# A change to a kernel

A Trainium2 kernel in Tile. Each change is traced through the code before it is run; then its result is given, and at the end why.

## The inputs

From the reference program:

~~~python
D_MODEL = 1024
BATCH = 1
SEQ = 1024
DEPTH = 1
HEAD_DIM = 64
DIL_PAIRS = ((128, 1), (512, 4), (2048, 16))
N_DIL_GROUPS = len(DIL_PAIRS)
HEADS_PER_DIL_GROUP = 4
N_DIL_HEADS = N_DIL_GROUPS * HEADS_PER_DIL_GROUP
DIL_WIDTH = N_DIL_HEADS * HEAD_DIM
DIL_OUT_WIDTH = HEADS_PER_DIL_GROUP * HEAD_DIM
N_FOX_HEADS = 8
FOX_WIDTH = N_FOX_HEADS * HEAD_DIM
FOX_BLOCK = 128
N_BRANCHES = 2
D_FF = -(-8 * D_MODEL // (3 * 256)) * 256
RMS_EPS = 1e-6
NEG_INF = -1e30
ATTN_SCALE = HEAD_DIM ** -0.5
IN_COLS = 3 * DIL_WIDTH + 3 * FOX_WIDTH + N_FOX_HEADS + N_BRANCHES * D_MODEL
kernel_name = 'hybrid_dilated_fox_gated_block'
_drawn_inputs = setup_inputs
def setup_inputs(seed: int = 0) -> dict:
    key = jax.random.key(seed)
    ks = jax.random.split(key, 13)
    f32 = jnp.float32
    def dense(k, shape, fan_in, gain=1.0):
        return jax.random.normal(k, shape, f32) * (gain * fan_in ** -0.5)
    return {
        'x': jax.random.normal(ks[0], (BATCH, SEQ, D_MODEL), f32),
        'norm_mix_g': 1.0 + 0.01 * jax.random.normal(ks[1], (DEPTH, D_MODEL), f32),
        'w_in': dense(ks[2], (DEPTH, D_MODEL, IN_COLS), D_MODEL),
        'b_fgt': jax.random.uniform(ks[3], (DEPTH, N_FOX_HEADS), f32, 1.0, 4.0),
        'b_gate': 0.01 * jax.random.normal(ks[4], (DEPTH, N_BRANCHES * D_MODEL), f32),
        'w_dil_out': dense(ks[5], (DEPTH, DIL_OUT_WIDTH, D_MODEL), DIL_OUT_WIDTH),
        'w_fox_out': dense(ks[6], (DEPTH, FOX_WIDTH, D_MODEL), FOX_WIDTH),
        'w_out': dense(ks[7], (DEPTH, D_MODEL, D_MODEL), D_MODEL),
        'norm_ffn_g': 1.0 + 0.01 * jax.random.normal(ks[8], (DEPTH, D_MODEL), f32),
        'w_ffn_in': dense(ks[9], (DEPTH, D_MODEL, 2 * D_FF), D_MODEL),
        'w_ffn_down': dense(ks[10], (DEPTH, D_FF, D_MODEL), D_FF),
        'norm_final_g': 1.0 + 0.01 * jax.random.normal(ks[11], (D_MODEL,), f32),
    }
def setup_inputs(seed=0):
    import zlib
    import numpy as np
    out = dict(_drawn_inputs(seed))
    spreads = {}
    factors = {'norm_mix_g': 8.0, 'b_gate': 30.178, 'norm_ffn_g': 34.111, 'norm_final_g': 31.996}
    for name, (base, spread) in spreads.items():
        noise = np.random.default_rng([zlib.crc32(name.encode()), seed]).standard_normal(out[name].shape)
        drawn = base * np.exp(spread * noise) if base else spread * noise
        out[name] = __import__('jax').numpy.asarray(drawn.astype(out[name].dtype))
    for name, factor in factors.items():
        out[name] = (out[name] * factor).astype(out[name].dtype)
    return out
~~~

## The kernel

This version passes the check below. Parts that the changes do not touch are left out, as marked.

~~~python
from contextlib import ExitStack
import concourse.bass as bass
import concourse.tile as tile
from concourse import bass_isa, mybir
from concourse.masks import make_identity
from concourse._compat import with_exitstack
F32 = mybir.dt.float32
F32R = mybir.dt.float32r
I32 = mybir.dt.int32
AF = mybir.ActivationFunctionType
ALU = mybir.AluOpType
PSUM = bass.MemoryType.PSUM
P = 128
D = 1024
S = 1024
KT = D // P
NT = S // P
HALF = 512
DH = 64
SCALE = DH ** -0.5
EPS = 1e-6
DIL_W = 768
FOX_W = 512
FOX0 = 3 * DIL_W
# ... lines 25 to 28 left out
NEG = -1e30
BIG = 1e33
SLOPES = [2.0 ** (-8.0 * k / 12.0) for k in range(1, 13)]
class Pair:
    def __init__(self, hi, lo):
        self.hi, self.lo = hi, lo
    def __getitem__(self, idx):
        return Pair(self.hi[idx], self.lo[idx])
# ... lines 37 to 53 left out
):
# ... lines 55 to 57 left out
    def pool_of(name, bufs, side="left"):
        return tc.tile_pool(name=name, bufs=bufs, side=side, reuse_waits="tile")
    wpool = ctx.enter_context(tc.tile_pool(name="wpool", bufs=2))
    cpool = ctx.enter_context(tc.tile_pool(name="cpool", bufs=1))
    small = ctx.enter_context(tc.tile_pool(name="small", bufs=4))
    right = ctx.enter_context(tc.tile_pool(name="right", bufs=1, side="right")).tile([P, 88], F32, name="right")
# ... lines 64 to 68 left out
    dpool = ctx.enter_context(tc.tile_pool(name="dpool", bufs=1, space=bass.MemoryType.DRAM))
    o_dram = dpool.tile([6, P, S], F32, name="o_dram")
    uid = [0]
    def nm(s):
        uid[0] += 1
        return f"{s}_{uid[0]}"
    def pd():
        return psd.tile([P, HALF], F32, tag="d", name=nm("pd"))
    def split(hi, lo, src):
        nc.scalar.activation(out=hi, in_=src, func=AF.Copy)
        return nc.vector.tensor_tensor(out=lo, in0=src, in1=hi.bitcast(F32), op=ALU.subtract)
    def mm3(psum, w, m, start, stop):
        nc.tensor.matmul(psum, w.hi, m.hi, start=start, stop=False)
        nc.tensor.matmul(psum, w.hi, m.lo, start=False, stop=False)
        last_mm[0] = nc.tensor.matmul(psum, w.lo, m.hi, start=False, stop=stop)
    last_mm = [None]
    last_w = [None]
    def load_w(src, kt, n, tag="w", bufs=2, pool=None, chunk=None, rpool=None, rbufs=2, shared=0, between=None):
        pool = pool or wpool
        row = -(-n // P) * P
        hi = pool.tile([P, kt, row], F32R, tag=tag + "h", name=nm("wh"), bufs=bufs)
        lo = pool.tile([P, kt, row], F32R, tag=tag + "l", name=nm("wl"), bufs=bufs)
        chunk = chunk or n
        for c0 in range(0, n, chunk):
            cs = slice(c0, min(n, c0 + chunk))
            own = rpool and c0 >= shared
            raw = (rpool if own else wpool).tile([P, kt, cs.stop - c0], F32, tag="wr", name=nm("wr"),
                                                 bufs=rbufs if own else 2)
# ... lines 97 to 104 left out
    ones = cpool.tile([P, P], F32, name="ones")
# ... lines 106 to 130 left out
    def norm_transpose(xt, gain, hT, col, pool, by_sqrt, bufs=2):
# ... lines 132 to 137 left out
        for k0 in range(0, KT, 4):
# ... lines 139 to 162 left out
    hT_all = Pair(hT_t[:, 0], hT_t[:, 1])
    hT = [hT_all[:, :, hh * HALF:(hh + 1) * HALF] for hh in range(2)]
    g_dram = dpool.tile([2 * KT, P, S], F32, name="g_dram")
    fqk_dram = dpool.tile([2, 4, 2, P, S], F32, name="fqk_dram")
    vf_dram = dpool.tile([NT, P, FOX_W], F32, name="vf_dram")
    dqk_dram = dpool.tile([2, 3, 2, P, S], F32, name="dqk_dram")
    vd_dram = dpool.tile([3, NT, P, 256], F32, name="vd_dram")
    STR = ((1, 4, 8), (1, 8, 8))
# ... lines 171 to 175 left out
    def ahead(pool, c0, dst, dl=1, sc=1.0):
# ... lines 177 to 182 left out
        for hh in range(2):
            st = pool.tile([P, dl, n], F32, tag="fst", name=nm("fst"), bufs=2)
            nc.scalar.activation(out=st[:], in_=view(pf[hh][:], dl), func=AF.Copy, scale=sc)
            nc.scalar.dma_start(out=residues(dst, dl, hh), in_=st[:])
    def dil_cols(u, g, a):
        return a * DIL_W + g * 256 + u * P
    TWOS = [[(0, g, a) for g in range(2)] for a in range(2)] + [[(0, 2, a), (1, 0, a)] for a in range(2)]
    TWOS.append([(1, g, 0) for g in (1, 2)])
    BESIDE = [(1, g, 1) for g in (1, 2)]
    B11, B21 = hT[0][:, :4], hT[0][:, 4:]
    B12, B22 = hT[1][:, :4], hT[1][:, 4:]
    def raw_w(src):
        t = wpool.tile([P, KT, P], F32, tag="wr", name=nm("wr"), bufs=2)
# ... lines 196 to 201 left out
    def left_side(pool, rg, ru, bufs):
        def pair(k, tag, bufs):
            return Pair(*[pool.tile([P, k, P], F32R, tag=tag + n, name=nm("w" + n), bufs=bufs) for n in "hl"])
        def fill(w, raw):
# ... lines 206 to 223 left out
    def projections(pool, T, c, dst, dls, sc, hl=False):
        T1, T2, T3, T4 = T
        def put(i, hh, op):
            st = pool.tile([P, dls[i], HALF // dls[i]], F32, tag="qo", name=nm("qo"), bufs=4)
            op(st[:], dls[i])
            if hl:
                flat = st[:].rearrange("p r i -> p (r i)")
                hi = pool.tile([P, HALF], F32R, tag="qh", name=nm("qh"), bufs=2)
                split(hi[:], flat, flat)
                d = dst[i][:, :, hh * HALF:(hh + 1) * HALF]
                nc.scalar.dma_start(out=d[0], in_=hi[:].bitcast(F32))
                nc.gpsimd.dma_start(out=d[1], in_=flat)
            else:
                nc.gpsimd.dma_start(out=residues(dst[i], dls[i], hh), in_=st[:])
        cc, v2, v3 = [pool.tile([P, HALF], F32, tag=n, name=nm(n), bufs=1) for n in ("cc", "v2", "v3")]
        A1, S12, S34, A22 = left_side(pool, *[raw_w(w_in[:, c0:c0 + P]) for c0 in c], 1)
        b1, b2, b3 = pd(), pd(), pd()
        def copy(out, bank, r=1):
            nc.scalar.activation(out=out, in_=view(bank[:], r), func=AF.Copy, scale=sc)
        def join(out, bank, other, r=1):
            p, q = view(bank[:], r), view(other[:], r)
            if sc == 1.0:
                nc.vector.tensor_tensor(out=out, in0=p, in1=q, op=ALU.add)
            else:
                nc.vector.scalar_tensor_tensor(out=out, in0=p, scalar=sc, in1=q, op0=ALU.mult, op1=ALU.add)
        flat = view(cc[:], 1), view(v2[:], 1), view(v3[:], 1)
        prod(b1, A1[:, :4], B11, True)
        copy(flat[0], b1)
        prod(b2, S12[:, 4:], T2, True)
        join(flat[1], b2, cc)
        prod(b1, A1[:, 4:], B21)
        put(0, 0, lambda o, r: copy(o, b1, r))
        prod(b2, S34[:, :4], T3)
        join(flat[2], b2, cc)
        prod(b3, S12[:, :4], T1, True)
        put(1, 1, lambda o, r: join(o, b3, v3, r))
        prod(b2, A22, T4)
        put(1, 0, lambda o, r: join(o, b2, cc, r))
        prod(b3, S34[:, 4:], B22)
        put(0, 1, lambda o, r: join(o, b3, v2, r))
# ... lines 264 to 267 left out
    half = [slice(0, 64), slice(64, 128)]
    def finish(pool, po, den, o):
        dn = pool.tile([P, HALF], F32, tag="den", name=nm("den"), bufs=1)
# ... lines 271 to 273 left out
        nc.vector.tensor_tensor(out=dn[:], in0=den[:], in1=rn[:], op=ALU.mult)
        nc.vector.scalar_tensor_tensor(out=dn[:], in0=dn[:], scalar=2.0, in1=rn[:],
                                       op0=ALU.subtract, op1=ALU.mult)
        nc.vector.scalar_tensor_tensor(out=o, in0=po[:], scalar=-1.0, in1=dn[:],
                                       op0=ALU.mult, op1=ALU.mult)
    def turns(ops):
        done = []
        for two in zip(*ops[::-1]):
            for o, a, b in two:
# ... lines 283 to 286 left out
                else:
                    with tc.issue_after(done[0].ins), tc.issue_after(done[1].ins):
                        mm()
    lf = cpool.tile([P, NT, 8], F32, name="lf")
    negc = cpool.tile([P, NT, 8], F32, name="negc")
    w0_ctx = pool_of("w0", 1, side="right")
    w0pool = w0_ctx.__enter__()
    def load_wv(w, cols):
        for c0, n, at in cols:
            raw = wpool.tile([P, KT, n], F32, tag="wr" if n == P else "wf", name=nm("wr"), bufs=2 if n == P else 1)
            nc.sync.dma_start(out=raw[:], in_=w_in[:, c0:c0 + n].rearrange("(k p) c -> p k c", p=P))
            last = split(w.hi[:, :, at:at + n], w.lo[:, :, at:at + n], raw[:])
        return last
    with pool_of("foxv", 2) as vpool:
        xts = []
        def load_x():
            i = len(xts)
            if i < NT:
                xts.append(vpool.tile([P, D], F32, tag="xt", name=nm("xt"), bufs=4))
                nc.sync.dma_start(out=xts[i][:], in_=x[i * P:(i + 1) * P, :])
        load_x()
        gain1 = load_gain(vpool, norm_mix_g)
        nc.gpsimd.memset(ones[:], 1.0)
        bg = cpool.tile([P, 16], F32, name="bg")
        bf = cpool.tile([P, 8], F32, name="bf")
        nc.gpsimd.dma_start(out=bf[0:1, :], in_=b_fgt[0:1, :])
        with nc.allow_non_contiguous_dma("per-partition gate bias"):
            nc.gpsimd.dma_start(out=bg[:], in_=b_gate[0].rearrange("(k p) -> p k", p=P))
        nc.gpsimd.partition_broadcast(bf[:], bf[0:1, :])
        wv = load_w(w_in[:, FOX0 + 2 * FOX_W:FGT0], KT, FOX_W, tag="wv", bufs=1, pool=vpool,
                    chunk=P, rpool=vpool, rbufs=3, shared=2 * P, between=load_x)
        def values(i):
            hh, c = divmod(i * P, HALF)
            st = vpool.tile([P, FOX_W], F32, tag="vst", name=nm("vst"), bufs=2)
            n = 256 if i < 2 else FOX_W
            for c0 in range(0, FOX_W, n):
                pv = pd()
                for k in range(KT):
                    mm3(pv[:, :n], hT[hh][:, k, c:c + P], wv[:, k, c0:c0 + n], k == 0, k == KT - 1)
                nc.vector.tensor_copy(st[:, c0:c0 + n], pv[:, :n])
            nc.gpsimd.dma_start(out=vf_dram[i], in_=st[:])
        for i in range(NT):
            load_x()
            hh, c = divmod(i * P, HALF)
            norm_transpose(xts[i][:], gain1, hT[hh], c, vpool, False)
            if i == NT - 3:
                w0 = Pair(*[w0pool.tile([P, KT, 264], F32R, name=nm("w0"), bufs=1) for _ in range(2)])
                load_wv(w0, [(2 * DIL_W, 128, 0), (2 * DIL_W + 128, 128, 128), (FGT0, 8, 256)])
# ... lines 335 to 479 stand in the diff
                pt = pd()
                kj = kx[e][:, j * P:(j + 1) * P]
                nc.tensor.matmul(pt[:, HALF - n:], kj, qx[e][:, qs], start=True, stop=False)
                nc.tensor.matmul(pt[:, HALF - n:], kj, ql[e][:, qs], start=False, stop=True)
                Lj = L[:, off[j]:off[j + 1]]
                c0 = HALF - width[j]
                nc.scalar.activation(out=Lj, in_=pt[:, c0:], func=AF.Identity,
                                     bias=negc[:, j, h:h + 1])
                if j >= 4 * b:
                    nc.gpsimd.affine_select(out=Lj[:, :P], in_=Lj[:, :P], compare_op=ALU.is_ge,
                                            fill=NEG, base=0, pattern=[[1, P]], channel_multiplier=-1)
                if j == 0:
                    if b == 0:
                        nc.vector.tensor_copy(Mx[:, :P], Lj[:, :P])
# ... lines 494 to 500 stand in the diff
            nj = 4 * b + 4
            runs = [(j, j + 2) for j in range(0, 4 * b, 2)] + [(j, j + 1) for j in range(4 * b, nj)]
            for j0, j1 in runs:
                Lr = L[:, off[j0]:off[j1]]
                n = j1 - j0
                c0 = HALF - width[j0]
                if n == 1:
                    nc.vector.tensor_tensor(out=Lr, in0=Lr, in1=Mx[:, c0:], op=ALU.subtract)
# ... lines 509 to 515 stand in the diff
                c0 = HALF - width[j]
                if j == 1 and c0:
                    nc.vector.tensor_copy(Mx[:, :c0], L[:, :c0])
                prev = L[:, c0:HALF] if j == 1 else Mx[:, c0:]
                nc.vector.tensor_tensor(out=Mx[:, c0:], in0=prev, in1=L[:, off[j]:off[j + 1]], op=ALU.add)
        def fox_values(pool, scs, pr, b):
            nj = 4 * b + 4
            for sc in scs:
                fox_exp(sc, b)
            po, den = pd(), pd()
# ... lines 526 to 550 stand in the diff
        for u, g, a in BESIDE:
            ahead(fpool, dil_cols(u, g, a), dqk_dram[u, g, a], STR[a][g], (SCALE, 1.0)[a])
        vd, last_pv = [None, None, None], [None]
# ... lines 554 to 570 stand in the diff
                pts = [pd(), pd()]
                ms = [P if j < NT - 1 else 64 for j in range(4 * jj, 4 * jj + 4)]
                turns([[(pts[e][:, i * P:i * P + m], rows(0, 1, e)[:, 0, j * P:(j + 1) * P],
                         rows(0, 0, e)[:, 0, j * P + b:j * P + 2 * m:2])
                        for i, (j, m) in enumerate(zip(range(4 * jj, NT), ms))] for e in range(2)])
                for e in range(2):
                    for a, m, w in ((0, 4, P),) if jj == 0 else ((0, 3, P), (3, 1, 64)):
                        nc.vector.scalar_tensor_tensor(
                            out=L0[e][:, 4 * jj + a:4 * jj + a + m, :w], scalar=-SLOPES[2 * u + e],
                            in0=R0[:, b:2 * w:2].unsqueeze(1).broadcast_to([P, m, w]),
                            in1=pts[e][:, a * P:a * P + m * w].rearrange("p (a c) -> p a c", a=m),
                            op0=ALU.mult, op1=ALU.add)
            pts = [pd(), pd()]
            turns([[(pts[e][:, i * P:(i + 1) * P], rows(2, 1, e)[:, b + 2 * i], rows(2, 0, e)[:, b + 2 * i])
                    for i in range(4)] for e in range(2)])
            for e in range(2):
                nc.vector.scalar_tensor_tensor(
                    out=L2[e][:], in0=R2[:].unsqueeze(1).broadcast_to([P, 4, P]), scalar=-SLOPES[8 + 2 * u + e],
                    in1=pts[e][:].rearrange("p (a c) -> p a c", a=4), op0=ALU.mult, op1=ALU.add)
            for r2 in range(2):
                r = b + 2 * r2
                pts = [pd(), pd()]
                turns([[(pts[e][:, kb * 256:kb * 256 + 256], rows(1, 1, e)[:, r + 4 * kb], rows(1, 0, e)[:, r])
                        for kb in range(2)] for e in range(2)])
                for e in range(2):
                    nc.vector.scalar_tensor_tensor(
                        out=L1[e][:, r2], in0=R1[:], scalar=-4.0 * SLOPES[4 + 2 * u + e],
                        in1=pts[e][:].rearrange("p (k i) -> p k i", k=2), op0=ALU.mult, op1=ALU.add)
# ... lines 599 to 609 stand in the diff
            nc.vector.tensor_copy(M0[:, 0], L0[:, 0, :64])
            nc.vector.tensor_tensor(out=M0[:, 1:], in0=L0[:, 1:, :64], in1=L0[:, :NT - 1, 64:], op=op)
            nc.vector.tensor_tensor(out=M2, in0=M2, in1=L2[:], op=op)
            for kb in range(2):
                nc.vector.tensor_tensor(out=M1, in0=M1, in1=L1[:, :, kb], op=op)
        def dil_exp(sc):
            L0, L1, L2, Mx = sc
            M0, M1, M2 = by_query(Mx)
            nc.vector.tensor_tensor(out=L0[:, :, :64], in0=L0[:, :, :64], in1=M0, op=ALU.subtract)
            nc.vector.tensor_tensor(out=L0[:, :NT - 1, 64:], in0=L0[:, :NT - 1, 64:], in1=M0[:, 1:],
                                    op=ALU.subtract)
            nc.scalar.activation(out=L0[:, :NT - 1], in_=L0[:, :NT - 1], func=AF.Exp)
            nc.scalar.activation(out=L0[:, NT - 1, :64], in_=L0[:, NT - 1, :64], func=AF.Exp)
            nc.vector.tensor_tensor(out=L2[:], in0=L2[:], in1=M2, op=ALU.subtract)
            nc.scalar.activation(out=L2[:], in_=L2[:], func=AF.Exp)
            for kb in range(2):
                nc.vector.tensor_tensor(out=L1[:, :, kb], in0=L1[:, :, kb], in1=M1, op=ALU.subtract)
            nc.scalar.activation(out=L1[:], in_=L1[:], func=AF.Exp)
            over_keys(sc, ALU.add)
        def dil_values(pool, scs, u, b):
            for sc in scs:
                dil_exp(sc)
            po, den = pd(), pd()
            todo = []
            for e in (1, 0):
                L0, L1, L2, _ = scs[e]
                p0, p1, p2 = po[half[e], :], *[po[half[e], :].rearrange(*v, **n) for *v, n in (
                    ("p (i r) -> p r i", dict(r=2)), ("p (m c) -> p c m", dict(c=4)))]
                one = [(p1[:, r2], 1, b + 2 * r2 + 4 * kb, L1[:, r2, kb]) for r2 in range(2) for kb in range(2)]
                one += [(p2[:, c2], 2, b + 2 * c2, L2[:, c2]) for c2 in range(4)]
                for j in range(NT):
                    m = P if j < NT - 1 else 64
                    one.append((p0[:, j * 64:j * 64 + m], 0, j, L0[:, j, :m]))
                todo.append(one)
            n = len(todo[0])
            for i in range(n):
                for e, one in zip((1, 0), todo):
                    dst, g, tt, src = one[i]
# ... lines 648 to 672 stand in the diff
                    ring["L1"] += [ov2[:, i * S:(i + 1) * S].rearrange("p (a b c) -> p a b c", a=2, b=2)
                                   for i in range(2)]
                if pend:
# ... lines 676 to 681 stand in the diff
            ahead(fpool, GATE0 + n * P, g_dram[n])
    with pool_of("gates", 2) as mpool:
        def land():
            return mpool.tile([P, S], F32, tag="land", name=nm("land"), bufs=4)
        ohl = {}
        def load_o(br, c0, n):
            o = Pair(mpool.tile([P, n, S], F32R, name=nm("oh"), bufs=1),
                     mpool.tile([P, n, S], F32R, name=nm("ol"), bufs=1))
            for c in range(n):
                raw = land()
                nc.gpsimd.dma_start(out=raw[:], in_=o_dram[c0 + c])
                if br == 0:
                    split(*[t[:, c].rearrange("p (i b) -> p b i", b=2) for t in (o.hi, o.lo)],
                          raw[:].rearrange("p (b i) -> p b i", b=2))
                else:
                    split(o.hi[:, c], o.lo[:, c], raw[:])
            ohl[br] = o
        def merge(br, dt):
            gt = land()
            nc.sync.dma_start(out=gt[:], in_=g_dram[br * KT + dt])
            nc.scalar.activation(out=gt[:], in_=gt[:], func=AF.Sigmoid,
                                 bias=bg[:, br * 8 + dt:br * 8 + dt + 1])
            if br == 1:
                ms[dt] = mpool.tile([P, S], F32, tag="m", name=nm("m"), bufs=LAG + 2)
            def evac(hh, pt):
                hs = slice(hh * HALF, (hh + 1) * HALF)
                m, g = ms[dt][:, hs], gt[:, hs]
                if br == 1:
                    nc.vector.tensor_tensor(out=m, in0=pt[:], in1=g, op=ALU.mult)
                else:
                    nc.vector.tensor_tensor(out=g, in0=pt[:], in1=g, op=ALU.mult)
                    nc.vector.tensor_tensor(out=m, in0=m, in1=g, op=ALU.add)
                    split(hT[hh].hi[:, dt], hT[hh].lo[:, dt], m)
            wsrc, kt = ((w_dil_out, 2), (w_fox_out, 4))[br]
            w = load_w(wsrc[:, dt * P:(dt + 1) * P], kt, P)
# ... lines 717 to 719 left out
        for n, (br, dt) in enumerate(merge_order):
# ... lines 721 to 723 left out
    f_ctx.__exit__(None, None, None)
    x1_dram = dpool.tile([NT, P, D], F32, name="x1_dram")
    x_ctx = pool_of("xpool", 1, side="right")
    x1 = x_ctx.__enter__().tile([P, NT, D], F32, name="x1")
    with pool_of("wout", 2) as mpool:
        gain2 = load_gain(mpool, norm_ffn_g)
        for c0 in range(0, D, HALF):
            ws = []
            for hh in range(2):
                pts = [pd() for _ in range(4)]
                def mms(t, k):
                    mm3(pts[t][:], hT[hh][:, k, t * P:(t + 1) * P], ws[k // 2][:, k % 2], k == 0, k == KT - 1)
                def take(t):
                    xs = x1[:, 4 * hh + t, c0:c0 + HALF]
                    nc.vector.tensor_tensor(out=xs, in0=pts[t][:], in1=xs, op=ALU.add)
                    if c0 > 0:
                        nc.scalar.dma_start(out=x1_dram[4 * hh + t], in_=x1[:, 4 * hh + t, :])
                        norm_transpose(x1[:, 4 * hh + t, :], gain2, hT[hh], t * P, mpool, True, 4)
                if hh == 0:
                    for k in range(KT):
                        if k % 2 == 0:
                            src = w_out[k * P:(k + 2) * P, c0:c0 + HALF]
# ... lines 746 to 762 left out
    t_ctx = pool_of("comb", 1)
    tT = t_ctx.__enter__().tile([P, 2, 3, 4, HALF], F32R, name="tT")
    T2, T3, T4 = [Pair(tT[:, 0, i], tT[:, 1, i]) for i in range(3)]
    T1 = B12
# ... lines 767 to 770 left out
    f1 = k_ctx.__enter__().tile([P, 4, HALF], F32, name="f1")
    with pool_of("first", 2) as fpool:
# ... lines 773 to 790 left out
        f2, f3, f4 = [fpool.tile([P, 4, HALF], F32, name=nm("f"), bufs=1) for _ in range(3)]
        def vec(out, p, q, op=ALU.subtract):
            nc.vector.tensor_tensor(out=out[:], in0=p[:], in1=q[:], op=op)
        def back(out, b):
            vec(out, b.hi.bitcast(F32), b.lo.bitcast(F32), ALU.add)
# ... lines 796 to 810 left out
    with pool_of("up", 1) as fpool:
        def tmp(n):
            return fpool.tile([P, HALF], F32, tag=n, name=nm(n), bufs=1)
# ... lines 814 to 844 left out
    groups, at = [], 0
# ... lines 846 to 848 left out
    with pool_of("down", 1) as fpool:
        acc = fpool.tile([P, NT, D], F32, name="acc", bufs=1)
        for gi, grp in enumerate(groups):
            last = gi == len(groups) - 1
# ... lines 853 to 911 left out
    for i, (shape, dtype) in enumerate(_OUTS):
# ... lines 913 to 919 left out
~~~

## The check

Each version is built for the chip and then run in the instruction-level simulator with its race detector on. The run must end, and the outputs must be finite and agree with the reference within bounds. A version can fail by a data race, a semaphore race, a deadlock, NaN or inf, wrong values, a read of memory that it has not written, or a refusal by the build. The simulator fills memory that was never written with NaN and refuses most reads of bytes that still belong to an earlier tile. Tile gives a tile its slot at its first write; tiles of one tag take their slots in the order in which the code first writes them, while other ready work may be reordered; a deadlock over slots is found when the kernel is built.

## Change 1, to the kernel above

~~~diff
--- before.py
+++ after.py
@@ -335,145 +335,150 @@
             if i > 0:
                 values(i - 1)
         values(NT - 1)
-    with pool_of("comb1", 1) as tpool:
-        T3, T2, T1, T4 = [Pair(t[:, 0], t[:, 1]) for t in (
-            tpool.tile([P, 2, 4, HALF], F32R, name=nm("tT")) for _ in range(4))]
-        T = T1, T2, T3, T4
-        def form(k0):
-            ks = slice(k0, k0 + 2)
-            f1, f2, f3, f4 = [wpool.tile([P, 2, HALF], F32, tag=t, name=nm("f"), bufs=2)
-                              for t in ("wh", "wh", "wl", "wl")]
-            def vec(out, p, q, op=ALU.subtract):
-                nc.vector.tensor_tensor(out=out[:], in0=p[:], in1=q[:], op=op)
-            def back(out, b):
-                vec(out, b.hi[:, ks].bitcast(F32), b.lo[:, ks].bitcast(F32), ALU.add)
-            def keep(t, f):
-                split(t.hi[:, ks], t.lo[:, ks], f[:])
-            back(f3, B11)
-            back(f2, B12)
-            back(f4, B22)
-            vec(f1, f2, f3)
-            keep(T1, f1)
-            vec(f2, f4, f2)
-            keep(T3, f2)
-            vec(f4, f4, f1)
-            keep(T2, f4)
-            back(f3, B21)
-            vec(f3, f3, f4)
-            keep(T4, f3)
-        with pool_of("dilv", 1) as vpool:
-            sts = [vpool.tile([P, 512], F32, name=nm("vst"), bufs=1) for _ in range(2)]
-            w12 = Pair(*[vpool.tile([P, KT, 512], F32R, name=nm("wv"), bufs=1) for _ in range(2)])
-            last = load_wv(w12, [(2 * DIL_W + 256 + i * P, P, i * P) for i in range(4)])
-            for g0, w, n in ((0, w0, 264), (1, w12, 512)):
-                for tt in range(NT):
-                    pv = pd()
-                    for k in range(KT):
-                        st = hT_all[:, k, tt * P:(tt + 1) * P] if g0 == 0 else hT_all[:, k, tt::8]
-                        mm3(pv[:, :n], st, w[:, k, :n], k == 0, k == KT - 1)
-                    st = sts[tt % 2]
-                    m = n // 256 * 256
-                    nc.scalar.activation(out=st[:, :m], in_=pv[:, :m], func=AF.Copy)
-                    if g0 == 0:
-                        nc.vector.tensor_tensor(out=lf[:, tt, :], in0=pv[:, 256:264], in1=bf[:], op=ALU.add)
-                        nc.scalar.dma_start(out=vd_dram[0, tt], in_=st[:, :m])
-                    else:
-                        nc.scalar.dma_start(out=vd_dram[1:3, tt].rearrange("g p c -> p g c"),
-                                            in_=st[:].rearrange("p (g c) -> p g c", g=2))
-            with tc.issue_after(last.ins):
-                form(0)
-                form(2)
-        w0_ctx.__exit__(None, None, None)
-        def decay(sums, az, u, t1, tot):
-            nc.gpsimd.memset(sums[:], 1.0)
-            nc.gpsimd.affine_select(out=sums[:, 0], in_=sums[:, 0], compare_op=ALU.is_ge, fill=0.0, base=0,
+    t_ctx = tc.tile_pool(name="comb1", bufs=1)
+    tpool = t_ctx.__enter__()
+    def place(n, name, dtype=F32R):
+        return tpool.tile([P, 2 * S], dtype, tag=f"T{n}", name=name, bufs=1)
+    T = [Pair(*[place(2 * n + i, nm("tT"))[:].rearrange("p (k c) -> p k c", k=4) for i in range(2)]) for n in range(4)]
+    T1, T2, T3, T4 = T
+    def form(k0):
+        ks = slice(k0, k0 + 2)
+        f1, f2, f3, f4 = [wpool.tile([P, 2, HALF], F32, tag=t, name=nm("f"), bufs=2)
+                          for t in ("wh", "wh", "wl", "wl")]
+        def vec(out, p, q, op=ALU.subtract):
+            nc.vector.tensor_tensor(out=out[:], in0=p[:], in1=q[:], op=op)
+        def back(out, b):
+            vec(out, b.hi[:, ks].bitcast(F32), b.lo[:, ks].bitcast(F32), ALU.add)
+        def keep(t, f):
+            split(t.hi[:, ks], t.lo[:, ks], f[:])
+        back(f3, B11)
+        back(f2, B12)
+        back(f4, B22)
+        vec(f1, f2, f3)
+        keep(T1, f1)
+        vec(f2, f4, f2)
+        keep(T3, f2)
+        vec(f4, f4, f1)
+        keep(T2, f4)
+        back(f3, B21)
+        vec(f3, f3, f4)
+        keep(T4, f3)
+    with pool_of("dilv", 1) as vpool:
+        sts = [vpool.tile([P, 512], F32, name=nm("vst"), bufs=1) for _ in range(2)]
+        w12 = Pair(*[vpool.tile([P, KT, 512], F32R, name=nm("wv"), bufs=1) for _ in range(2)])
+        last = load_wv(w12, [(2 * DIL_W + 256 + i * P, P, i * P) for i in range(4)])
+        for g0, w, n in ((0, w0, 264), (1, w12, 512)):
+            for tt in range(NT):
+                pv = pd()
+                for k in range(KT):
+                    st = hT_all[:, k, tt * P:(tt + 1) * P] if g0 == 0 else hT_all[:, k, tt::8]
+                    mm3(pv[:, :n], st, w[:, k, :n], k == 0, k == KT - 1)
+                st = sts[tt % 2]
+                m = n // 256 * 256
+                nc.scalar.activation(out=st[:, :m], in_=pv[:, :m], func=AF.Copy)
+                if g0 == 0:
+                    nc.vector.tensor_tensor(out=lf[:, tt, :], in0=pv[:, 256:264], in1=bf[:], op=ALU.add)
+                    nc.scalar.dma_start(out=vd_dram[0, tt], in_=st[:, :m])
+                else:
+                    nc.scalar.dma_start(out=vd_dram[1:3, tt].rearrange("g p c -> p g c"),
+                                        in_=st[:].rearrange("p (g c) -> p g c", g=2))
+        with tc.issue_after(last.ins):
+            form(0)
+            form(2)
+    w0_ctx.__exit__(None, None, None)
+    def decay(sums, az, u, t1, tot):
+        nc.gpsimd.memset(sums[:], 1.0)
+        nc.gpsimd.affine_select(out=sums[:, 0], in_=sums[:, 0], compare_op=ALU.is_ge, fill=0.0, base=0,
+                                pattern=[[1, P]], channel_multiplier=-1)
+        z = lf[:].rearrange("p a b -> p (a b)")
+        nc.vector.tensor_scalar(out=t1[:], in0=z, scalar1=-1.0, scalar2=None, op0=ALU.mult)
+        nc.vector.tensor_tensor(out=az[:], in0=z, in1=t1[:], op=ALU.min)
+        nc.scalar.activation(out=az[:], in_=az[:], func=AF.Exp)
+        nc.vector.tensor_scalar(out=u[:], in0=az[:], scalar1=1.0, scalar2=None, op0=ALU.add)
+        nc.vector.tensor_scalar(out=t1[:], in0=u[:], scalar1=-1.0, scalar2=None, op0=ALU.add)
+        nc.vector.tensor_tensor(out=az[:], in0=az[:], in1=t1[:], op=ALU.subtract)
+        nc.vector.reciprocal(out=t1[:], in_=u[:])
+        nc.vector.tensor_tensor(out=az[:], in0=az[:], in1=t1[:], op=ALU.mult)
+        nc.scalar.activation(out=u[:], in_=u[:], func=AF.Ln)
+        nc.vector.tensor_tensor(out=az[:], in0=az[:], in1=u[:], op=ALU.add)
+        nc.vector.scalar_tensor_tensor(out=z, in0=z, scalar=0.0, in1=az[:],
+                                       op0=ALU.min, op1=ALU.subtract)
+        pc = pd()
+        nc.tensor.matmul(pc[:, 0:64], sums[:, 0], z, start=True, stop=True)
+        nc.tensor.matmul(pc[:, 64:128], sums[:, 1], z, start=True, stop=True)
+        nc.vector.tensor_copy(tot[:], pc[:, 64:128].rearrange("p (a b) -> p a b", a=NT))
+        for i in range(1, NT - 1):
+            nc.vector.tensor_tensor(out=tot[:, i, :], in0=tot[:, i, :], in1=tot[:, i - 1, :], op=ALU.add)
+        nc.vector.tensor_scalar(out=negc[:, 0, :], in0=pc[:, 0:8], scalar1=-1.0, scalar2=None,
+                                op0=ALU.mult)
+        nc.vector.scalar_tensor_tensor(out=negc[:, 1:, :],
+                                       in0=pc[:, 8:64].rearrange("p (a b) -> p a b", b=8), scalar=-1.0,
+                                       in1=tot[:, 0:NT - 1, :], op0=ALU.mult, op1=ALU.subtract)
+    with pool_of("proj", 1) as upool:
+        cums = [upool.tile([P] + d, F32, name=n, bufs=1) for n, d in (
+            ("sums", [2, P]), ("az", [NT * 8]), ("u", [NT * 8]), ("t1", [NT * 8]), ("tot", [NT, 8]))]
+        for pr in range(0, 4, 2):
+            for a in range(2):
+                c0 = FOX0 + a * FOX_W + pr * P
+                projections(upool, T, (c0, c0 + P), [fqk_dram[a, pr + i] for i in range(2)], (1, 1),
+                            (SCALE, 1.0)[a], True)
+            if pr == 0:
+                decay(*cums)
+        for two in TWOS:
+            projections(upool, T, [dil_cols(*t) for t in two], [dqk_dram[t] for t in two],
+                        [STR[a][g] for u, g, a in two], (SCALE, 1.0)[two[0][2]])
+    def quarter(t, i, n=S):
+        return t[:, i * n:(i + 1) * n]
+    qx, kx, ql = [[quarter(place(n, name), e) for e in range(2)] for n, name in ((4, "qx"), (5, "kx"), (2, "ql"))]
+    mx, dl1, dl2 = [place(n, name, F32) for n, name in ((3, "mx"), (6, "dl1"), (7, "dl2"))]
+    v_half = [place(n, nm("v"), F32)[:] for n in range(2)]
+    vf = [v.rearrange("p (t a b d) -> p t a b d", t=NT // 2, a=4, b=2) for v in v_half]
+    def maxima(b):
+        return [quarter(mx, 2 * b + e, HALF) for e in range(2)]
+    f_ctx = pool_of("beside", 1, "right")
+    fpool = f_ctx.__enter__()
+    with pool_of("attention", 1) as apool:
+        R0 = apool.tile([P, 256], F32, name="R0", bufs=1)
+        R1 = apool.tile([P, 2, 256], F32, name="R1", bufs=1)
+        R2 = apool.tile([P, P], F32, name="R2", bufs=1)
+        def tables():
+            ri, r1 = quarter(dl2, 0, 256).bitcast(I32), quarter(dl2, 1, HALF).bitcast(I32)
+            odd, oddf = quarter(dl2, 2, P).bitcast(I32), quarter(dl2, 3, P)
+            r1 = r1.rearrange("p (a c) -> p a c", a=2)
+            nc.gpsimd.iota(out=ri, pattern=[[1, 256]], base=0, channel_multiplier=-1)
+            nc.vector.tensor_copy(R0[:], ri)
+            nc.vector.tensor_scalar(out=R2[:], in0=R0[:, :P], scalar1=8.0, scalar2=None, op0=ALU.mult)
+            nc.gpsimd.affine_select(out=R0[:], in_=R0[:], compare_op=ALU.is_ge, fill=BIG, base=0,
+                                    pattern=[[1, 256]], channel_multiplier=-1)
+            nc.gpsimd.affine_select(out=R0[:], in_=R0[:], compare_op=ALU.is_ge, fill=BIG, base=P,
+                                    pattern=[[-1, 256]], channel_multiplier=1)
+            nc.gpsimd.affine_select(out=R2[:], in_=R2[:], compare_op=ALU.is_ge, fill=BIG, base=0,
                                     pattern=[[1, P]], channel_multiplier=-1)
-            z = lf[:].rearrange("p a b -> p (a b)")
-            nc.vector.tensor_scalar(out=t1[:], in0=z, scalar1=-1.0, scalar2=None, op0=ALU.mult)
-            nc.vector.tensor_tensor(out=az[:], in0=z, in1=t1[:], op=ALU.min)
-            nc.scalar.activation(out=az[:], in_=az[:], func=AF.Exp)
-            nc.vector.tensor_scalar(out=u[:], in0=az[:], scalar1=1.0, scalar2=None, op0=ALU.add)
-            nc.vector.tensor_scalar(out=t1[:], in0=u[:], scalar1=-1.0, scalar2=None, op0=ALU.add)
-            nc.vector.tensor_tensor(out=az[:], in0=az[:], in1=t1[:], op=ALU.subtract)
-            nc.vector.reciprocal(out=t1[:], in_=u[:])
-            nc.vector.tensor_tensor(out=az[:], in0=az[:], in1=t1[:], op=ALU.mult)
-            nc.scalar.activation(out=u[:], in_=u[:], func=AF.Ln)
-            nc.vector.tensor_tensor(out=az[:], in0=az[:], in1=u[:], op=ALU.add)
-            nc.vector.scalar_tensor_tensor(out=z, in0=z, scalar=0.0, in1=az[:],
-                                           op0=ALU.min, op1=ALU.subtract)
-            pc = pd()
-            nc.tensor.matmul(pc[:, 0:64], sums[:, 0], z, start=True, stop=True)
-            nc.tensor.matmul(pc[:, 64:128], sums[:, 1], z, start=True, stop=True)
-            nc.vector.tensor_copy(tot[:], pc[:, 64:128].rearrange("p (a b) -> p a b", a=NT))
-            for i in range(1, NT - 1):
-                nc.vector.tensor_tensor(out=tot[:, i, :], in0=tot[:, i, :], in1=tot[:, i - 1, :], op=ALU.add)
-            nc.vector.tensor_scalar(out=negc[:, 0, :], in0=pc[:, 0:8], scalar1=-1.0, scalar2=None,
-                                    op0=ALU.mult)
-            nc.vector.scalar_tensor_tensor(out=negc[:, 1:, :],
-                                           in0=pc[:, 8:64].rearrange("p (a b) -> p a b", b=8), scalar=-1.0,
-                                           in1=tot[:, 0:NT - 1, :], op0=ALU.mult, op1=ALU.subtract)
-        with pool_of("proj", 1) as upool:
-            cums = [upool.tile([P] + d, F32, name=n, bufs=1) for n, d in (
-                ("sums", [2, P]), ("az", [NT * 8]), ("u", [NT * 8]), ("t1", [NT * 8]), ("tot", [NT, 8]))]
-            for pr in range(0, 4, 2):
-                for a in range(2):
-                    c0 = FOX0 + a * FOX_W + pr * P
-                    projections(upool, T, (c0, c0 + P), [fqk_dram[a, pr + i] for i in range(2)], (1, 1),
-                                (SCALE, 1.0)[a], True)
-                if pr == 0:
-                    decay(*cums)
-            for two in TWOS:
-                projections(upool, T, [dil_cols(*t) for t in two], [dqk_dram[t] for t in two],
-                            [STR[a][g] for u, g, a in two], (SCALE, 1.0)[two[0][2]])
-    f_ctx = pool_of("beside", 1)
-    fpool = f_ctx.__enter__()
-    R0 = fpool.tile([P, 256], F32, name="R0", bufs=1)
-    R1 = fpool.tile([P, 2, 256], F32, name="R1", bufs=1)
-    R2 = fpool.tile([P, P], F32, name="R2", bufs=1)
-    with pool_of("dilm", 1) as mpool:
-        ri = mpool.tile([P, 256], I32, name="ri", bufs=1)
-        nc.gpsimd.iota(out=ri[:], pattern=[[1, 256]], base=0, channel_multiplier=-1)
-        nc.vector.tensor_copy(R0[:], ri[:])
-        nc.vector.tensor_scalar(out=R2[:], in0=R0[:, :P], scalar1=8.0, scalar2=None, op0=ALU.mult)
-        nc.gpsimd.affine_select(out=R0[:], in_=R0[:], compare_op=ALU.is_ge, fill=BIG, base=0,
-                                pattern=[[1, 256]], channel_multiplier=-1)
-        nc.gpsimd.affine_select(out=R0[:], in_=R0[:], compare_op=ALU.is_ge, fill=BIG, base=P,
-                                pattern=[[-1, 256]], channel_multiplier=1)
-        nc.gpsimd.affine_select(out=R2[:], in_=R2[:], compare_op=ALU.is_ge, fill=BIG, base=0,
-                                pattern=[[1, P]], channel_multiplier=-1)
-        odd = mpool.tile([P, P], I32, name="odd", bufs=1)
-        oddf = mpool.tile([P, P], F32, name="oddf", bufs=1)
-        nc.vector.tensor_scalar(out=odd[:], in0=ri[:, :P], scalar1=1, scalar2=None, op0=ALU.bitwise_and)
-        nc.vector.tensor_copy(oddf[:], odd[:])
-        nc.vector.scalar_tensor_tensor(out=R2[:], in0=oddf[:], scalar=BIG, in1=R2[:],
-                                       op0=ALU.mult, op1=ALU.add)
-        r1 = mpool.tile([P, 2, 256], I32, name="r1", bufs=1)
-        nc.gpsimd.iota(out=r1[:], pattern=[[-1, 2], [1, 256]], base=0, channel_multiplier=-2)
-        nc.vector.tensor_copy(R1[:], r1[:])
-        nc.gpsimd.affine_select(out=R1[:], in_=R1[:], compare_op=ALU.is_ge, fill=BIG, base=0,
-                                pattern=[[-1, 2], [1, 256]], channel_multiplier=-2)
-        nc.gpsimd.affine_select(out=R1[:], in_=R1[:], compare_op=ALU.is_ge, fill=BIG, base=P,
-                                pattern=[[1, 2], [-1, 256]], channel_multiplier=2)
-    with pool_of("attention", 1) as apool:
-        def fox_qk(pool, ql, pr):
-            qx = [pool.tile([P, S], F32R, tag=f"qx{e}", name=nm("qx"), bufs=1) for e in range(2)]
-            kx = [pool.tile([P, S], F32R, tag=f"kx{e}", name=nm("kx"), bufs=1) for e in range(2)]
+            nc.vector.tensor_scalar(out=odd, in0=ri[:, :P], scalar1=1, scalar2=None, op0=ALU.bitwise_and)
+            nc.vector.tensor_copy(oddf[:], odd)
+            nc.vector.scalar_tensor_tensor(out=R2[:], in0=oddf, scalar=BIG, in1=R2[:],
+                                           op0=ALU.mult, op1=ALU.add)
+            nc.gpsimd.iota(out=r1, pattern=[[-1, 2], [1, 256]], base=0, channel_multiplier=-2)
+            nc.vector.tensor_copy(R1[:], r1)
+            nc.gpsimd.affine_select(out=R1[:], in_=R1[:], compare_op=ALU.is_ge, fill=BIG, base=0,
+                                    pattern=[[-1, 2], [1, 256]], channel_multiplier=-2)
+            nc.gpsimd.affine_select(out=R1[:], in_=R1[:], compare_op=ALU.is_ge, fill=BIG, base=P,
+                                    pattern=[[1, 2], [-1, 256]], channel_multiplier=2)
+        def fox_qk(pr):
             eng = nc.gpsimd if pr == 0 else nc.scalar
             for e in range(2):
                 q, k = [fqk_dram[a, pr, :, half[e], :] for a in range(2)]
                 for to, src in ((kx, k), (qx, (q[0], q[0]))):
                     for i in range(2):
-                        eng.dma_start(out=to[e][half[i], :].bitcast(F32), in_=src[i])
-                eng.dma_start(out=ql[e][:DH, :].bitcast(F32), in_=q[1])
-            return qx, ql, kx
-        def fox_scores(pool, qk, h, b):
-            qx, ql, kx = qk
+                        eng.dma_start(out=to[e][half[i]].bitcast(F32), in_=src[i])
+                eng.dma_start(out=ql[e][:DH].bitcast(F32), in_=q[1])
+        def fox_scores(pool, h, b):
             e = h % 2
             nj = 4 * b + 4
             width = [HALF - P * max(0, j - 4 * b) for j in range(nj)]
             off = [sum(width[:j]) for j in range(nj + 1)]
             L = pool.tile([P, off[nj]], F32, tag=f"L{b}", name=nm("L"), bufs=2)
-            Mx = pool.tile([P, HALF], F32, tag="Mx", name=nm("Mx"), bufs=4)
+            Mx = maxima(b)[e]
             for j in range(nj):
                 n = max(width[j], 256)
                 qs = slice((b + 1) * HALF - n, (b + 1) * HALF)
@@ -494,7 +499,7 @@
                 else:
                     prev = L[:, c0:HALF] if j == 1 else Mx[:, c0:]
                     nc.vector.tensor_tensor(out=Mx[:, c0:], in0=prev, in1=Lj, op=ALU.max)
-            nc.gpsimd.partition_all_reduce(Mx[:], Mx[:], P, bass_isa.ReduceOp.max)
+            nc.gpsimd.partition_all_reduce(Mx, Mx, P, bass_isa.ReduceOp.max)
             return L, Mx, width, off
         def fox_exp(sc, b):
             L, Mx, width, off = sc
@@ -509,7 +514,7 @@
                 else:
                     L3 = Lr.rearrange("p (a c) -> p a c", a=n)
                     nc.vector.tensor_tensor(out=L3, in0=L3,
-                                            in1=Mx[:].unsqueeze(1).broadcast_to([P, n, HALF]),
+                                            in1=Mx.unsqueeze(1).broadcast_to([P, n, HALF]),
                                             op=ALU.subtract)
                 nc.scalar.activation(out=Lr, in_=Lr, func=AF.Exp)
             for j in range(1, nj):
@@ -526,25 +531,25 @@
             for j in range(nj - 1, -1, -1):
                 for e in (1, 0):
                     L, _, width, off = scs[e]
-                    nc.tensor.matmul(po[half[e], HALF - width[j]:], vf[:, j, pr, e], L[:, off[j]:off[j + 1]],
+                    nc.tensor.matmul(po[half[e], HALF - width[j]:], vf[j // 4][:, j % 4, pr, e], L[:, off[j]:off[j + 1]],
                                      start=(j == nj - 1), stop=(j == 0), skip_group_check=True)
             for e in (1, 0):
-                nc.tensor.matmul(den[half[e], :], ones[:, :64], scs[e][1][:], start=True, stop=True)
+                nc.tensor.matmul(den[half[e], :], ones[:, :64], scs[e][1], start=True, stop=True)
             o = pool.tile([P, HALF], F32, tag="o", name=nm("o"), bufs=2)
             finish(pool, po, den, o[:])
             nc.gpsimd.dma_start(out=o_dram[2 + pr, :, b * HALF:(b + 1) * HALF], in_=o[:])
         pend = None
-        ql = [apool.tile([P, S], F32R, tag=f"ql{e}", name=f"ql{e}", bufs=1) for e in range(2)]
-        for e in range(2):
-            nc.vector.memset(ql[e][DH:, :].bitcast(F32), 0.0)
         for pr in range(4):
-            qk = fox_qk(apool, ql, pr)
+            fox_qk(pr)
             if pr == 0:
-                vf = apool.tile([P, NT, 4, 2, DH], F32, tag="v", name="vf", bufs=1)
-                nc.gpsimd.dma_start(out=vf[:].rearrange("p t a b d -> p t (a b d)"),
-                                    in_=vf_dram.rearrange("t p c -> p t c"))
+                for e in range(2):
+                    nc.vector.memset(ql[e][DH:].bitcast(F32), 0.0)
+                for i, t in enumerate(vf):
+                    nc.gpsimd.dma_start(out=t.rearrange("p t a b d -> p t (a b d)"),
+                                        in_=vf_dram[4 * i:4 * i + 4].rearrange("t p c -> p t c"))
+                tables()
             for b in range(2):
-                unit = [fox_scores(apool, qk, 2 * pr + e, b) for e in range(2)], pr, b
+                unit = [fox_scores(apool, 2 * pr + e, b) for e in range(2)], pr, b
                 if pend:
                     fox_values(apool, *pend)
                 pend = unit
@@ -554,17 +559,16 @@
         def load_vd(g):
             nc.gpsimd.dma_start(out=vd[g].rearrange("p t a b d -> p t (a b d)"),
                                 in_=vd_dram[g].rearrange("t p c -> p t c"))
-        def dil_qk(pool, u):
+        def dil_qk(u):
             qk = [[None, None] for _ in range(3)]
             for g in range(3):
                 for a in range(2):
-                    qk[g][a] = pool.tile([P, STR[a][g], S // STR[a][g]], F32, tag=f"{'q' if g else 'k'}{'l' if g > 1 else 'x'}{a}",
-                                         name=nm("dqk"), bufs=1)
-                    nc.scalar.dma_start(out=qk[g][a][:].rearrange("p r i -> p (r i)"), in_=dqk_dram[u, g, a])
+                    qk[g][a] = (kx, qx, ql)[g][a].bitcast(F32).rearrange("p (r i) -> p r i", r=STR[a][g])
+                    nc.scalar.dma_start(out=qk[g][a].rearrange("p r i -> p (r i)"), in_=dqk_dram[u, g, a])
             return qk
         def dil_scores(pool, qk, u, b):
             L0, L2, L1 = [ring[n][2 * b:2 * b + 2] for n in ("L0", "L2", "L1")]
-            Mx = [pool.tile([P, HALF], F32, tag="Mx", name=nm("Mx"), bufs=4) for e in range(2)]
+            Mx = maxima(b)
             def rows(g, a, e):
                 return qk[g][a][half[e]]
             for jj in range(2):
@@ -599,11 +603,11 @@
             scs = list(zip(L0, L1, L2, Mx))
             for sc in scs:
                 over_keys(sc, ALU.max)
-                nc.gpsimd.partition_all_reduce(sc[3][:], sc[3][:], P, bass_isa.ReduceOp.max)
+                nc.gpsimd.partition_all_reduce(sc[3], sc[3], P, bass_isa.ReduceOp.max)
             return scs
         def by_query(Mx):
-            return (Mx[:].rearrange("p (a c) -> p a c", a=NT), Mx[:].rearrange("p (i r) -> p r i", r=2),
-                    Mx[:].rearrange("p (m c) -> p c m", c=4))
+            return (Mx.rearrange("p (a c) -> p a c", a=NT), Mx.rearrange("p (i r) -> p r i", r=2),
+                    Mx.rearrange("p (m c) -> p c m", c=4))
         def over_keys(sc, op):
             L0, L1, L2, Mx = sc
             M0, M1, M2 = by_query(Mx)
@@ -648,25 +652,24 @@
                     last_pv[0] = nc.tensor.matmul(dst, vd[g][:, tt, u, e], src, start=(i == 0), stop=(i == n - 1),
                                                   skip_group_check=True)
             for e in (1, 0):
-                nc.tensor.matmul(den[half[e], :], ones[:, :64], scs[e][3][:], start=True, stop=True)
+                nc.tensor.matmul(den[half[e], :], ones[:, :64], scs[e][3], start=True, stop=True)
             o = pool.tile([P, HALF], F32, tag="o", name=nm("o"), bufs=2)
             finish(pool, po, den, o[:])
             nc.gpsimd.dma_start(out=o_dram[u, :, b * HALF:(b + 1) * HALF], in_=o[:])
-        dims = dict(L0=[NT, P], L2=[4, P], L1=[2, 2, 256])
-        ring = {n: [apool.tile([P] + d, F32, tag=n if n == "L0" else "d" + n, name=nm(n), bufs=4 if n == "L2" else 2)
-                    for _ in range(4 if n == "L2" else 2)] for n, d in dims.items()}
+        ring = {"L0": [apool.tile([P, NT, P], F32, tag="L0", name=nm("L0"), bufs=2) for _ in range(2)],
+                "L1": [quarter(dl1, i).rearrange("p (a b c) -> p a b c", a=2, b=2) for i in range(2)],
+                "L2": [quarter(dl2, i, HALF).rearrange("p (a b) -> p a b", a=4) for i in range(4)]}
         def over():
             return apool.tile([P, 3 * S], F32, tag="L1", name=nm("over"), bufs=2)
         for u in range(2):
-            qk = dil_qk(apool, u)
+            qk = dil_qk(u)
             for b in range(2):
                 scs = dil_scores(apool, qk, u, b)
                 if u == b == 0:
                     fox_values(apool, *pend)
                     pend = None
-                    vd01 = apool.tile([P, 2, NT, 2, 2, DH], F32, tag="v", name="vd01", bufs=1)
                     ov1, ov2 = over(), over()
-                    vd[:] = vd01[:, 0], vd01[:, 1], ov1[:, :2 * S].rearrange("p (t a b d) -> p t a b d", t=NT, a=2, b=2)
+                    vd[:] = [t.rearrange("p (t a b d) -> p t a b d", t=NT, a=2, b=2) for t in (*v_half, ov1[:, :2 * S])]
                     for g in range(3):
                         load_vd(g)
                     ring["L0"] += [t.rearrange("p (a b) -> p a b", a=NT) for t in (ov1[:, 2 * S:], ov2[:, 2 * S:])]
@@ -676,6 +679,7 @@
                     dil_values(apool, *pend)
                 pend = scs, u, b
         dil_values(apool, *pend)
+    t_ctx.__exit__(None, None, None)
     for i, (br, dt) in enumerate(merge_order):
         n = br * KT + dt
         with tc.issue_after(last_pv[0].ins) if i == 2 * KT - 1 else ExitStack():
~~~

### Trace

1. The hunks in order.
 - Hunk 1a: `comb1`, still `tpool`, is now held open through `t_ctx`. `place(n, name)` makes `[P, 2 * S]` tiles under tags T0 to T7, `bufs=1`. `T` takes all eight as four hi/lo pairs. `form`, `dilv`, `decay` and `proj` are only dedented.
 - Hunk 1b: `quarter`, `qx`, `kx`, `ql`, `mx`, `dl1`, `dl2`, `v_half`, `vf` and `maxima` are new names over second-generation tiles of T0 to T7.
 - Hunk 1c: `beside` moves to the right side. R0, R1 and R2 move to `attention`. `tables()` uses `dl2` as scratch. `fox_qk` writes the shared `kx`, `qx`, `ql`.
 - Hunks 2 and 3: `Mx` is now a slice.
 - Hunk 4: `vf[j // 4][:, j % 4, pr, e]`, the `ql` memset after the loads, two loads of `vf`, then the call of `tables()`.
 - Hunks 5 and 6: `dil_qk` views of `kx`, `qx`, `ql`; `maxima(b)` for the dilated units.
 - Hunks 7 and 8: rings L1 and L2 over `dl1`, `dl2`; `vd` over `v_half` and `ov1`; `t_ctx.__exit__` after the attention pool.

2. Shapes of the first generation. `place(2 * n + i, ...)` for n 0 to 3 and i 0, 1 covers tags T0 to T7 once each. One tile is 2048 * 4 = 8 KiB per partition, and `"p (k c) -> p k c", k=4` gives c = 512 = HALF. So T1 has T0/T1, T2 has T2/T3, T3 has T4/T5, T4 has T6/T7. That is 64 KiB, the size of the old four `[P, 2, 4, HALF]` tiles. `T1, T2, T3, T4 = T` agrees with `T = T1, T2, T3, T4`. Closed.

3. Space in the attention phase. The old tags were qx, kx, ql (six of 4 KiB = 24), v 16, Mx 8, dL1 8, dL2 8, which is 64 KiB. The eight places total 64 KiB too. R0, R1 and R2 only move pool. Growth is about nothing, so no sum is needed.

4. Pool order. On the left, `apool` opens over `tpool` and leaves first; `t_ctx.__exit__` follows. On the right, `w0_ctx.__exit__` comes before `f_ctx` opens, and `f_ctx.__exit__` comes before `x_ctx` opens. Each side is a stack. Closed.

5. `tables()` scratch in `dl2`. `ri` = columns 0 to 255, `odd` = quarter(2, P) = 256 to 383, `oddf` = quarter(3, P) = 384 to 511, `r1` = quarter(1, HALF) = 512 to 1023. They are disjoint. `iota` writes `ri` before `tensor_copy(R0[:], ri)` reads it, and `iota` writes `r1` before its copy. The L2 ring takes 512-column quarters of `dl2` later, when the scores write them; tile dependencies order that. All operands are SBUF, so GpSimd may use them.

6. `maxima`. For b = 0: columns 0 to 511 and 512 to 1023; for b = 1: 1024 to 1535 and 1536 to 2047. Four slots, as with `bufs=4`. Unit (pr, b) is consumed by `fox_values` one unit later, and its slices come round again two units later. Reads and rewrites of the same bytes are tracked by Tile. For b == 0 and j == 0, all columns are copied since width[0] = 512. Closed, on the printed lines.

7. `vf` halves: 4 * 4 * 2 * 64 = 2048 elements, one place. j = 0 gives half 0 index 0, j = 3 gives index 3, j = 4 gives half 1 index 0, j = 7 gives index 3. The loads take `vf_dram[0:4]` and `[4:8]`. `vd` views need 8 * 2 * 2 * 64 = 2048, which fits. `v_half` is reloaded after the last `fox_values` in program order. Closed.

8. How many tiles do `qx`, `kx`, `ql` hold? The line is `[[quarter(place(n, name), e) for e in range(2)] for n, name in ((4, "qx"), (5, "kx"), (2, "ql"))]`. The call `place(n, name)` stands inside the inner comprehension over e, so Python evaluates it once per e. For "kx": e = 0 makes tile A under tag T5 and keeps its columns 0 to 1023; e = 1 makes a different tile B under tag T5 and keeps its columns 1024 to 2047. By contrast, `mx`, `dl1` and `dl2` call `place` once each. Six tiles therefore exist where three slots exist, since `bufs=1`.

9. Can A and B live one after the other? First writes: `fox_qk(0)`, e = 0, writes `kx[0]` into A, which takes T5 once the pair T3's lo tile is released after the projections. At e = 1, `eng.dma_start(out=to[e][half[i]]...)` with `to = kx` is B's first write. B needs A's slot. A is released only after all its accessors. Those include the `kj` reads of h = 2, 4, 6, the writes of `fox_qk(1)` to `fox_qk(3)` for e = 0, and the `dil_qk` use as `(kx, qx, ql)[0][0]` for u = 0 and 1.

10. Could the scheduler run all of A's work first, leaving B for later? Fox unit (0, 0) makes an `L0` tile for e = 0 and one for e = 1, with `bufs=2`. The e = 1 tile comes from matmuls on `kx[1]` and `qx[1]`, both in second tiles that have no slot. The unit of pr = 1, b = 0 needs a third `L0` tile. It comes after the e = 1 tile in the tag's first-write order, and it needs one of the two released.

11. That release needs `fox_values` of unit (0, 0). Its `po` matmuls run `for e in (1, 0)`, reading the e = 1 `L` as well, and `finish` needs both halves. The `den` matmul reads `scs[e][1]` of e = 1. So h = 2 cannot get its `L0`, its score tiles from `pd()` are never copied out, the reads of A behind them never all happen, and A is never released. B waits for A, A's last readers wait for L tiles, and those wait for B. This is a cycle on every schedule, and the dilated scores close it again: `rows(g, a, e)` takes `qk[g][a]` for a = 0 and a = 1 in one matmul, which are A and B at once.

12. Does the repeated name "qx" matter? Two tiles get the same `name`; whether the builder objects is not shown, so nothing rests on it. Is `ql` the same case? `ql[0]` and `ql[1]` are two tiles of T2, and the memset of `ql[1][DH:]` is stuck in the same way.

13. Other candidates. `dil_qk` splits 1024 columns by r = 1, 4 or 8 and bitcasts F32R slices to F32, as the old tiles' dtype had it; sizes match. The L1 ring is 2 * 2 * 256 = 1024 in each half of `dl1`; `over()` stays 3072 within the old L1 tag of 3328. Nothing there fails sooner.

14. Weighing. Data placement, space and pool order close. The certain fault is the double `place` per name: two simultaneously live tiles on a tag with one slot. The forecast is a deadlock over slots, found when the kernel is built.

Verdict before the run: it deadlocks (chance of passing: 3 in 100).

### Result

The version deadlocked.

~~~text
DeadlockException: Deadlock detected!
Tile ql_2467 (needed by I-2491, InstDMACopy from kernel.py::474) is waiting for a slot of tag 'T2' of pool 'comb1' (bufs=1); all of that tag's slots are held by ql_2466.
Tile kx_2465 (needed by I-2487, InstDMACopy from kernel.py::473) is waiting for a slot of tag 'T5' of pool 'comb1' (bufs=1); all of that tag's slots are held by kx_2464.
Tile qx_2463 (needed by I-2489, InstDMACopy from kernel.py::473) is waiting for a slot of tag 'T4' of pool 'comb1' (bufs=1); all of that tag's slots are held by qx_2462.
Tile wh_729_5459 (needed by I-5463, InstActivation from kernel.py::78) is waiting for a slot of tag 'wh' of pool 'wpool' (bufs=2); all of that tag's slots are held by wh_705_5326, wh_718_5411.
Tile wr_745_5537 (needed by I-5538, InstDMACopy from kernel.py::97) is waiting for a slot of tag 'wr' of pool 'wpool' (bufs=2); all of that tag's slots are held by wr_731_5461, wr_738_5499.
If the tiles on a line above must be live at the same time, raise bufs= for their tag or give some of them another tag.
  line 919, in kernel: with _tile.TileContext(nc, schedule_with_timeline_sim=True) as tc:
~~~

## Trying a fix

Step 8 found this fault. The message shows it three times: `ql_2467` waits on `T2` held by `ql_2466`, `kx_2465` on `T5` held by `kx_2464`, `qx_2463` on `T4` held by `qx_2462`, each with `bufs=1`. Each name needs one `place` call.

~~~diff
--- before.py
+++ after.py
@@ -430,5 +430,5 @@
     def quarter(t, i, n=S):
         return t[:, i * n:(i + 1) * n]
-    qx, kx, ql = [[quarter(place(n, name), e) for e in range(2)] for n, name in ((4, "qx"), (5, "kx"), (2, "ql"))]
+    qx, kx, ql = [[quarter(t, e) for e in range(2)] for t in (place(4, "qx"), place(5, "kx"), place(2, "ql"))]
     mx, dl1, dl2 = [place(n, name, F32) for n, name in ((3, "mx"), (6, "dl1"), (7, "dl2"))]
     v_half = [place(n, nm("v"), F32)[:] for n in range(2)]
~~~

Both halves of `qx`, `kx` and `ql` now lie in one tile per tag, at columns 0 to 1023 and 1024 to 2047, so T2, T4 and T5 each need one slot after the projections. The eight places stay at 64 KiB. The `wh` and `wr` waits should clear with them. The risk left is a second fault behind the deadlock, such as space on the right side for `beside`; the printed views and lifetimes agree, so a pass is likely. Chance of passing: 84 in 100.

The patched version passed the check.

The pass confirms that one `place` call each for `qx`, `kx` and `ql` clears the slot waits, and that the `wh` and `wr` waits went with them; the patched version was not run on a chip. The patch cures the fault for the check and gives up no part of the change: the halves still share places T4, T5 and T2. The feared second fault on the right side did not appear.

## Why change 1 failed

One slot of a tag serves one tile until that tile's last use, so two tiles needed together cannot share a tag with `bufs=1`. The rule comes from the code's `bufs=1` and from the message. Before the change, `tag=f"qx{e}"`, `tag=f"kx{e}"` and `tag=f"ql{e}"` gave each half a tag and a slot of its own.

On a chip. The build stops while the instructions are being ordered, so no program exists and nothing reaches a chip.

The trace in hindsight. The forecast was right. Step 8 decided it, by counting six tiles against three slots; steps 9 to 11 closed the cycle. Step 6 is false at "all columns are copied since width[0] = 512". The line is `nc.vector.tensor_copy(Mx[:, :P], Lj[:, :P])`, so 128 columns are copied. Columns 128 to 511 are first written at j = 1, where c0 = 512 - 384 = 128 and `prev = L[:, c0:HALF]`, so the conclusion of that step survives, and the patched version passed with these lines unchanged. The message shows both tiles of each name, which settles step 12's doubt about repeated names: scheduling was reached with both present.

To carry over. Where a change folds separately tagged tiles into slices of shared `bufs=1` places, count how often the allocating call runs, above all inside a nested comprehension, and compare the tiles live together with the slots of the tag.
